# A change to a kernel

A Trainium2 kernel in Tile. Each change is traced through the code before it is run; then its result is given, and at the end why.

## The inputs

From the reference program:

~~~python
D_MODEL = 1024
BATCH = 1
SEQ = 512
DEPTH = 2
DA_HEADS = 4
DA_QK_DIM = 64
DA_V_DIM = 2 * DA_QK_DIM
DA_ROT_DIM = DA_QK_DIM // 4
ROPE_THETA = 500000.0
Q_BLOCK = 128
RET_HEADS = 4
RET_QK_DIM = 32
RET_V_DIM = 2 * RET_QK_DIM
RET_THETA = 10000.0
RET_CHUNK = 128
POOL_GROUPS = 4
POOL_DIM = 64
POOL_WINDOWS = (2, 4, 8, 16)
DA_WIDTH = DA_HEADS * DA_V_DIM
RET_WIDTH = RET_HEADS * RET_V_DIM
POOL_WIDTH = POOL_GROUPS * POOL_DIM
MIX_WIDTH = DA_WIDTH + RET_WIDTH + POOL_WIDTH
SPLIT_SIZES = (DA_HEADS * 2 * DA_QK_DIM, DA_HEADS * 2 * DA_QK_DIM, DA_WIDTH,
               RET_HEADS * RET_QK_DIM, RET_HEADS * RET_QK_DIM, RET_WIDTH, RET_WIDTH,
               POOL_WIDTH)
IN_WIDTH = 2560
D_FF = 2816
CONV_WIDTH = 3
EPS = 1e-6
HEAD_DIM = 64
N_HEADS_TOTAL = D_MODEL // HEAD_DIM
N_SB_HEADS = N_HEADS_TOTAL // 4
DIL_GROUPS = ((128, 1), (512, 4), (2048, 16))
N_DIL_GROUPS = len(DIL_GROUPS)
HEADS_PER_GROUP = (N_HEADS_TOTAL - N_SB_HEADS) // N_DIL_GROUPS
def setup_inputs(seed=0):
    out = dict(first_inputs(seed))
    for name, value in second_inputs(seed + 1).items():
        if name != "x":
            out[name + "_2"] = value
    return out
def setup_inputs(seed=0):
    import zlib
    import numpy as np
    out = dict(_drawn_inputs(seed))
    spreads = {}
    factors = {'norm_ffn1_2': 4.159, 'norm_mix_2': 3.731, 'norm_ffn2_2': 4.237}
    for name, (base, spread) in spreads.items():
        noise = np.random.default_rng([zlib.crc32(name.encode()), seed]).standard_normal(out[name].shape)
        drawn = base * np.exp(spread * noise) if base else spread * noise
        out[name] = __import__('jax').numpy.asarray(drawn.astype(out[name].dtype))
    for name, factor in factors.items():
        out[name] = (out[name] * factor).astype(out[name].dtype)
    return out
~~~

## The kernel

This version passes the check below. Parts that the changes do not touch are left out, as marked.

~~~python
import math
from contextlib import ExitStack
import ml_dtypes
import numpy as np
import concourse.bass as bass
import concourse.tile as tile
from concourse import mybir
from concourse._compat import with_exitstack
F32 = mybir.dt.float32
F32R = mybir.dt.float32r
BF = mybir.dt.bfloat16
AF = mybir.ActivationFunctionType
OP = mybir.AluOpType
AX = mybir.AxisListType.X
L = 2
D = 1024
T = 512
NT = T // 128
KD = D // 128
FF = 2816
KF = FF // 128
EPS = 1e-6
NEG = -1e30
CHUNK = 1024
MM3 = 640
STAGES = [(kind, l) for l in range(L) for kind in ("mix1", "mlp1")]
STAGES += [(kind, l) for l in range(L) for kind in ("ffn1", "mix2", "ffn2")]
MIX_ORDER = (4, 5, 0, 1, 2, 6, 7, 3)
N_CHUNKS = {"mix1": 20 + 8, "mlp1": 2 * KF + KF, "ffn1": 3 * KF, "ffn2": 3 * KF, "mix2": 40 + 4 + 8}
class Stream:
    def __init__(self, nc, raw_pool, split_pool, n_raw, n_split):
        self.nc, self.raw_pool, self.split_pool = nc, raw_pool, split_pool
        self.n_raw, self.n_split = n_raw, n_split
        self.specs, self.raw, self.parts = [], {}, {}
        self.loaded = self.split = self.taken = 0
        self.done = set()
        self.oldest = 0
    def load_ahead(self):
        while self.loaded < len(self.specs) and self.loaded - self.split < self.n_raw:
            t = self.raw_pool.tile([128, CHUNK], F32, name="wraw")
            self.nc.sync.dma_start(t, self.specs[self.loaded])
            self.raw[self.loaded] = t
            self.loaded += 1
    def split_ahead(self):
        while self.split < len(self.specs) and self.split - self.oldest < self.n_split:
            self.load_ahead()
            t = self.raw.pop(self.split)
            hi = self.split_pool.tile([128, CHUNK], F32R, name="whi")
            lo = self.split_pool.tile([128, CHUNK], F32R, name="wlo")
            self.nc.scalar.activation(hi, t, AF.Copy)
            self.nc.vector.tensor_sub(lo, t, hi.bitcast(F32))
            self.parts[self.split] = (hi, lo)
            self.split += 1
            self.load_ahead()
    def take(self):
        i = self.taken
        self.taken += 1
        self.split_ahead()
        return i, self.parts[i]
    def release(self, i):
        self.done.add(i)
        del self.parts[i]
        while self.oldest in self.done:
            self.done.remove(self.oldest)
            self.oldest += 1
        self.split_ahead()
class Background:
    def __init__(self):
        self.work, self.credit = [], 0.0
class Block:
    def __init__(self, tc, ctx, a, out):
        self.tc, self.nc, self.a, self.out = tc, tc.nc, a, out
        pool = lambda name, bufs=1, **kw: ctx.enter_context(tc.tile_pool(name=name, bufs=bufs, **kw))
# ... lines 74 to 87 left out
    def tick(self, ns):
        self.clock += ns
        while self.pending and self.pending[0][0] <= self.clock:
            self.pending.pop(0)[2]()
        self.run_soon()
        for b in (self.bg, self.side):
            b.credit += ns
            while b.work and b.credit > 0:
                b.credit -= self.step(b)
            if not b.work:
                b.credit = min(b.credit, 0.0)
    @staticmethod
    def step(b):
        try:
            return next(b.work[0])
        except StopIteration:
            b.work.pop(0)
            return 0.0
    def after(self, ns, f):
        self.soon.append((self.clock + ns, f))
    def run_soon(self, always=False):
        while self.soon and (always or self.soon[0][0] <= self.clock):
            self.soon.pop(0)[1]()
    def until(self, ready):
        self.forced = True
        while not ready():
            self.run_soon(True)
            for b in (self.bg, self.side):
                if b.work:
                    self.step(b)
        self.forced = False
    def drain(self):
        self.until(lambda: not self.bg.work and not self.side.work)
    def bank(self, tag, name):
        return self.psum.tile([128, 512], F32, name=name, tag=tag)
    def flip(self):
        self.dense_tag = "b" if self.dense_tag == "a" else "a"
    def split_to(self, hi, lo, src):
        self.nc.scalar.activation(hi, src, AF.Copy)
        self.nc.vector.tensor_sub(lo, src, hi.bitcast(F32))
    def rstd(self, out, ss, n):
        w = ss.shape[-1]
        self.nc.gpsimd.tensor_scalar(out, ss, 1.0 / n, EPS, op0=OP.mult, op1=OP.add)
        self.nc.gpsimd.tensor_tensor(out, out, self.mhalf[:, :w], op=OP.pow)
    def load_gain(self, src):
        g = self.gains.tile([128, D], F32, name="gain")
        self.nc.sync.dma_start(g, bass.AP(tensor=src.tensor, offset=src.offset, ap=[[0, 128], [1, D]]))
        return g
    def mm3a(self, ps, w, h, first, last):
        mm = self.nc.tensor.matmul
        mm(ps, w[0], h[0], start=first, stop=False)
        mm(ps, w[0], h[1], start=False, stop=False)
        mm(ps, w[1], h[0], start=False, stop=last)
    def mm3b(self, ps, h, w, first, last):
        mm = self.nc.tensor.matmul
        mm(ps, h[0], w[0], start=first, stop=False)
        mm(ps, h[0], w[1], start=False, stop=False)
        mm(ps, h[1], w[0], start=False, stop=last)
    def square_sum(self, acc, src, scale=1.0):
        s = self.sq.tile([128, 512], BF, name="sqs")
        self.nc.scalar.activation(s, src, AF.Square, scale=scale, accum_out=acc)
    def x_ready(self, t, n, ss):
        self.square_sum(ss[:, n:n + 1], self.X[:, t, n * 512:(n + 1) * 512])
    def new_h(self):
        self.H = (self.keep.tile([128, KD, T], F32R, name="h_hi"), self.keep.tile([128, KD, T], F32R, name="h_lo"))
    def x_rstd(self, ss):
        r = self.small.tile([128, 2], F32, name="rs")
        self.nc.gpsimd.tensor_add(r[:, 0:1], ss[:, 0:1], ss[:, 1:2])
        self.rstd(r[:, 1:2], r[:, 0:1], D)
        return r[:, 1:2]
    def scaled_rows(self, t, r, gain):
        parts = []
        for n in range(2):
            xn = self.small.tile([128, 512], F32, name="xn", bufs=4)
            self.nc.vector.scalar_tensor_tensor(xn, self.X[:, t, n * 512:(n + 1) * 512], r,
                                                gain[:, n * 512:(n + 1) * 512], op0=OP.mult, op1=OP.mult)
            parts.append(xn)
        return parts
    def to_h(self, t, parts, tag):
        nc = self.nc
        for n in range(2):
            p = self.psum.tile([128, 4, 128], F32, name="ph", tag=tag)
            for j in range(4):
                nc.tensor.transpose(p[:, j, :], parts[n][:, j * 128:(j + 1) * 128], self.ident)
            hi = self.H[0][:, 4 * n:4 * n + 4, t * 128:(t + 1) * 128]
            lo = self.H[1][:, 4 * n:4 * n + 4, t * 128:(t + 1) * 128]
            self.split_to(hi, lo, p)
    def later(self, ns, t, f):
        self.pending.append((self.clock + ns, t, f))
        self.pending.sort(key=lambda x: x[0])
    def flush(self, t):
        while True:
            i = next((i for i, x in enumerate(self.pending) if x[1] <= t), None)
            if i is None:
                return
            self.pending.pop(i)[2]()
    def fm(self, evacs, halves=False):
# ... lines 185 to 213 left out
    def fm_block(self, ps, w, c, n):
        for k in range(KD):
            wk = [x[:, k * 128:(k + 1) * 128] for x in w]
            self.mm3a(ps[:, c], wk, [x[:, k, c] for x in self.H], k == 0, k == KD - 1)
            self.tick(MM3 * n / 512)
    def tm(self, nk, width, rows, evac, tag, tail=0, opens=False):
# ... lines 220 to 222 left out
        ps = [self.psum.tile([128, width], F32, name="pb", tag=tag) for _ in range(NT)]
        def one(w, k, t):
            j = k % per
            wk = [x[:, j * width:(j + 1) * width] for x in w]
            self.mm3b(ps[t], rows(k, t), wk, k == 0, k == nk - 1)
            self.tick(MM3 * width / 512)
# ... lines 229 to 251 left out
    def finish(self, nk, rows, gain, scale=None, post=None, final=False):
# ... lines 253 to 256 left out
        ss = [self.small.tile([128, 2], F32, name=f"ss{t}", tag="ss", bufs=8) for t in range(NT)]
        if post is not None:
            y0 = [None] * NT
            ys = [self.small.tile([128, 4], F32, name=f"ys{t}", tag="ss", bufs=8) for t in range(NT)]
        def part0(t, ps):
            if post is None:
                x = self.X[:, t, :512]
                nc.vector.scalar_tensor_tensor(x, ps, scale, x, op0=OP.mult, op1=OP.add)
                self.x_ready(t, 0, ss[t])
            else:
                y0[t] = ps
                self.square_sum(ys[t][:, 0:1], ps)
                nc.vector.tensor_mul(ps, ps, post[:, :512])
        def part1(t, ps):
# ... lines 271 to 278 left out
            def add():
                nc.vector.tensor_mul(ps, ps, post[:, 512:])
                for n, src in ((0, y0[t]), (1, ps)):
                    x = self.X[:, t, n * 512:(n + 1) * 512]
                    nc.vector.scalar_tensor_tensor(x, src, ys[t][:, 3:4], x, op0=OP.mult, op1=OP.add)
                def sums():
                    self.x_ready(t, 0, ss[t])
                    normed(t)
                self.later(1900, t, sums)
            self.later(1200, t, add)
        def normed(t):
            self.x_ready(t, 1, ss[t])
            r = self.x_rstd(ss[t])
            def rows_of_h():
                parts = self.scaled_rows(t, r, gain)
                if final:
                    for n in range(2):
                        nc.sync.dma_start(self.out[0, t * 128:(t + 1) * 128, n * 512:(n + 1) * 512], parts[n])
                else:
                    inside = t < (2 if post is not None else NT - 1)
                    self.later(1800 if inside else math.inf, t, lambda: self.to_h(t, parts, first))
            self.later(2300, t, rows_of_h)
        self.tm(nk, 512, rows, part0, first)
        if not final:
            self.new_h()
        self.tm(nk, 512, rows, part1, last, tail=3 if post is None else 4)
        self.dense_tag = last
        self.n_half = 4
        if final:
            self.flush(NT)
    def begin(self, gain):
# ... lines 310 to 319 left out
        def sums(t):
            ss = self.small.tile([128, 2], F32, name="ss", tag="ss", bufs=8)
            for n in range(2):
                self.x_ready(t, n, ss)
            r[t] = self.x_rstd(ss)
        def scaled(t):
            rows[t] = self.scaled_rows(t, r[t], gain)
        def chain(t):
            sums(t)
            scaled(t)
        def turn(t):
            self.to_h(t, rows.pop(t), "b")
            if t == 1:
                self.st.n_split, self.opened = n_split, 1
        chain(0)
        sums(1)
        n_split, self.st.n_split = self.st.n_split, 2
        self.opened = 0
# ... lines 338 to 344 left out
    def mlp(self, conv, next_gain, final, post=None):
        nc = self.nc
        hid = (self.phase.tile([128, KF, T], F32R, name="hid_hi"), self.phase.tile([128, KF, T], F32R, name="hid_lo"))
        acts = {}
        def put(f, h):
            nc.scalar.activation(hid[0][:, f], h, AF.Copy)
            nc.vector.tensor_sub(hid[1][:, f], h, hid[0][:, f].bitcast(F32))
        def swiglu(i, ps):
            f, up = divmod(i, 2)
            if not up:
                g = self.phase.tile([128, 512], F32, name="act", bufs=3)
                nc.scalar.activation(g, ps, AF.Silu)
                acts[f] = g
            else:
                g = acts.pop(f)
                nc.vector.tensor_mul(g, g, ps)
                put(f, g)
        def conv_gelu(i, ps):
            f, val = divmod(i, 2)
            cw, cb = conv
            c = self.phase.tile([128, 512], F32, name="cv", tag="act", bufs=3)
# ... lines 366 to 369 left out
            if not val:
                nc.scalar.activation(c, c, AF.Gelu_apprx_tanh)
                acts[f] = c
            else:
                g = acts.pop(f)
                nc.gpsimd.tensor_mul(g, g, c)
                put(f, g)
        e = [lambda ps, i=i: (conv_gelu if conv else swiglu)(i, ps) for i in range(2 * KF)]
        self.fm(e[:4], halves=True)
        self.fm(e[4:])
# ... lines 380 to 382 left out
    def mlp1(self, l, next_gain, final):
        nc, a = self.nc, self.a
        cw = self.phase.tile([128, 3, 2 * KF], F32, name="cw")
        cb = self.phase.tile([128, 2 * KF + 12], F32, name="cb")[:, :2 * KF]
        nc.sync.dma_start(cw, a["conv_w"][l])
        nc.sync.dma_start(cb, a["conv_b"][l])
        post = a["norm_mlp_post"][l]
        self.mlp((cw, cb), next_gain, final, post)
    def ffn(self, l, next_gain, final):
        self.mlp(None, next_gain, final)
    def scratch(self, name):
        return self.phase.tile([128, 512], F32, name=name, tag="scr", bufs=self.n_scr)
    def spare(self, name):
        return self.small.tile([128, 512], F32, name=name, tag="xn", bufs=4)
    def rope(self, out, ps, mask, cos, sin):
        nc = self.nc
        sh = self.scratch("sh")
        nc.vector.stream_shuffle(sh, ps, mask)
        nc.vector.tensor_mul(out, ps, cos)
        nc.gpsimd.tensor_mul(sh, sh, sin)
        nc.gpsimd.tensor_add(out, out, sh)
    ROPE16 = [i ^ 8 if i < 16 else i for i in range(32)]
    ROPE32 = [i ^ 16 for i in range(32)]
    def fm_parts(self, tag, bufs):
        return [self.phase.tile([128, T], F32R, name=f"{tag}_{s}", tag=tag, bufs=bufs) for s in ("hi", "lo")]
    def other_tag(self):
        self.bg_tag = "b" if self.dense_tag == "a" else "a"
    def load_masks(self, n):
        consts = BF_CONSTS[:n]
        w = sum(n for _, n in consts)
        t = self.phase.tile([128, w], BF, name="masks")
        self.nc.gpsimd.dma_start(t, self.a["c_bf"][:, :w])
        at = 0
        for name, width in consts:
            setattr(self, name, t[:, at:at + width])
            at += width
        return t
    def mix1(self, l, next_gain, final):
        nc, a, ph = self.nc, self.a, self.phase
        self.n_scr = 10
        self.other_tag()
        lam_init = 0.8 - 0.6 * math.exp(-0.3 * l)
        load = nc.sync.dma_start
        rope_da = ph.tile([128, 2, T], F32, name="rope_da")
        load(rope_da, a["c_rope16"])
        rope_da = rope_da[:, 0], rope_da[:, 1]
        lams = self.scratch("lams")[:, :256].rearrange("p (a d) -> p a d", a=4)
        s = a["lambdas"][l]
        load(lams, bass.AP(tensor=s.tensor, offset=s.offset, ap=[[0, 128], [64, 4], [1, 64]]))
        v_da = ph.tile([128, NT, 512], F32, name="v_da")
        vg = ph.tile([128, NT, 512], F32, name="vg")
        mix = {None: None}
        self.mix_tiles = [self.fm_parts("mix", 16)]
        small = ph.tile([128, 56], F32, name="small")
        cols, lam, share = small[:, :8], small[:, 8:16], small[:, 16:50].rearrange("p (c n) -> p c n", c=2)
        load(cols, a["mix_cols"][l])
        pw = ph.tile([128, 2, 128], F32, name="pw")
        rope_q, rope_k = [], []
        def late_loads():
            load = nc.gpsimd.dma_start
            self.load_masks(3)
            for src, tabs in (("c_rope_rq", rope_q), ("c_rope_rk", rope_k)):
                for j in range(2):
                    tabs.append(self.spare(src[2:] + str(j)))
                    load(tabs[j], a[src][:, j])
            nc.gpsimd.memset(pw, 0.0)
            for s in range(2):
                p = slice(64 * s, 64 * s + 64)
                load(pw[p, :, p], a["pool_w"][l, p])
            load(share, a["c_share"])
        post = a["norm_mix_post"][l]
        neglam = lam[:, 5:6]
        def lambdas():
            nc.vector.tensor_mul(lams[:, 0], lams[:, 0], lams[:, 1])
            nc.vector.tensor_mul(lams[:, 2], lams[:, 2], lams[:, 3])
            nc.vector.reduce_sum(lam[:, 0:1], lams[:, 0], axis=AX)
            nc.vector.reduce_sum(lam[:, 1:2], lams[:, 2], axis=AX)
            nc.scalar.activation(lam[:, 2:4], lam[:, 0:2], AF.Exp)
            nc.vector.tensor_sub(lam[:, 4:5], lam[:, 3:4], lam[:, 2:3])
            nc.vector.tensor_scalar(lam[:, 5:6], lam[:, 4:5], -lam_init, None, op0=OP.add)
            nc.vector.tensor_scalar(cols[:, 0:1], cols[:, 0:1], 1.0 - lam_init, None, op0=OP.mult)
        fm, u = {}, {}
        new_fm = lambda name, dt=F32: ph.tile([128, T], dt, name="fm" + name, tag="fm", bufs=10)
        def to_fm(name, mask, tab):
            def evac(ps):
                fm[name] = new_fm(name)
                self.rope(fm[name], ps, mask, *tab)
            return evac
        def to_parts(name, free):
            def evac(ps):
                raw = self.scratch("raw")
                self.rope(raw, ps, self.ROPE16, *rope_da)
                def split():
                    self.until(lambda: free in mix)
                    fm[name] = new_fm(name + "h", F32R), new_fm(name + "l", F32R)
                    self.split_to(*fm[name], raw)
                    fm[name, "at"] = self.clock
                self.after(4500, split)
            return evac
        def to_u(c):
            def evac(ps):
                self.until(lambda: ("scored", 1) in mix)
                u[c] = new_fm(f"u{c}")
                nc.scalar.activation(u[c], ps, AF.Copy)
            return evac
        def to_tm(dst):
            def evac(t, ps):
                nc.scalar.activation(dst[:, t], ps, AF.Copy)
            return evac
        h_rows = lambda k, t: [x[:, k, t * 128:(t + 1) * 128] for x in self.H]
# ... lines 493 to 495 left out
        def to_vg(t, ps):
            nc.scalar.activation(vg[:, t, :256], ps[:, :256], AF.Copy)
            nc.scalar.activation(vg[:, t, 256:], ps[:, 256:], AF.Silu)
        self.tm(KD, 512, h_rows, to_vg, dense, tail=4, opens=True)
# ... lines 500 to 511 left out
        def rows(k, t):
            k = MIX_ORDER[k]
            self.until(lambda: k in mix)
            return [x[:, t * 128:(t + 1) * 128] for x in mix[k]]
        self.finish(KD, rows, next_gain, post=post, final=final)
    def new_mix(self):
        return self.mix_tiles.pop() if self.mix_tiles else self.fm_parts("mix", 16)
    def diff_attention(self, fm, v, neglam, gcol, mix):
        nc = self.nc
        units = [(h, t) for h in range(4) for t in range(NT)]
        raw, e, at, rec, o, oms = {}, {}, {}, {}, {}, {}
        def scores(h, t):
            n = 128 * (t + 1)
            q, k = fm[f"q{h}"], fm[f"k{h}"]
            if t == 0:
                rec[h] = self.small.tile([128, NT, 2], F32, name="rec", bufs=4)
            st = self.small.tile([128, 8], F32, name="st")
            es = [(self.bank(self.bg_tag, "psc"), self.scratch("e")) for _ in range(2)]
            for ps, _ in es:
                nc.tensor.matmul(ps[:, n - 128:n], self.ident_bf, self.causal_qk, start=True, stop=False,
                                 skip_group_check=True)
            for j, (a, b) in enumerate(((0, 0), (0, 1), (1, 0))):
                for m, (ps, _) in enumerate(es):
                    p = slice(64 * m, 64 * m + 64)
                    nc.tensor.matmul(ps[:, :n], q[a][p, n - 128:n], k[b][p, :n], start=False, stop=j == 2,
                                     skip_group_check=True)
            for m, (ps, _) in enumerate(es):
                nc.vector.reduce_max(st[:, m:m + 1], ps[:, :n], axis=AX, negate=True)
            nc.vector.tensor_scalar(st[:, 2:4], st[:, 0:2], 0.125, None, op0=OP.mult)
            for m in range(2):
                ps, x = es[m]
                nc.scalar.activation(x[:, :n], ps[:, :n], AF.Exp, bias=st[:, 2 + m:3 + m], scale=0.125,
                                     accum_out=st[:, 4 + m:5 + m])
            raw[h, t] = es, st
            if t == NT - 1:
                mix["scored", h] = True
        def weigh(h, t):
            n = 128 * (t + 1)
            es, st = raw.pop((h, t))
            r = rec[h][:, t]
            nc.vector.reciprocal(r, st[:, 4:6])
            nc.vector.scalar_tensor_tensor(st[:, 6:7], r[:, 1:2], st[:, 4:5], neglam, op0=OP.mult, op1=OP.mult)
            x0, x1 = es[0][1], es[1][1]
            nc.vector.scalar_tensor_tensor(x0[:, :n], x1[:, :n], st[:, 6:7], x0[:, :n], op0=OP.mult, op1=OP.add)
            e[h, t] = x0
        def turn(h, t):
            n = 128 * (t + 1)
            x = e.pop((h, t))
            ps = self.bank(self.bg_tag, "pat")
            for b in range(t + 1):
                nc.tensor.transpose(ps[:, b * 128:(b + 1) * 128], x[:, b * 128:(b + 1) * 128], self.ident)
            y = self.scratch("at")
            nc.scalar.activation(y[:, :n], ps[:, :n], AF.Copy)
            at[h, t] = y
        def values(h, t):
            y = at.pop((h, t))
            if t == 0:
                o[h] = self.psum.tile([128, NT, 128], F32, name="po", tag=self.bg_tag)
                oms[h] = self.small.tile([128, 3, NT], F32, name="oms")
# ... lines 571 to 573 left out
            s = self.sq.tile([128, 512], BF, name="sqs")
# ... lines 575 to 578 left out
        def norm(h):
            m = oms.pop(h)
            nc.vector.tensor_mul(m[:, 2], m[:, 1], rec[h][:, :, 0])
            x = self.scratch("on").rearrange("p (t d) -> p t d", t=NT)
            nc.vector.tensor_mul(x, o.pop(h), m[:, 2, :, None].to_broadcast([128, NT, 128]))
            return x
        def store(h, x):
            ps = self.bank(self.bg_tag, "pot")
            for t in range(NT):
                nc.tensor.transpose(ps[:, t * 128:(t + 1) * 128], x[:, t], self.ident)
            mix[h] = self.new_mix()
            self.split_scaled(mix[h], ps, gcol)
# ... lines 591 to 612 left out
    def split_scaled(self, dst, ps, col):
        nc = self.nc
        nc.scalar.activation(dst[0], ps, AF.Identity, bias=0.0, scale=col)
        nc.vector.scalar_tensor_tensor(dst[1], ps, col, dst[0].bitcast(F32), op0=OP.mult, op1=OP.subtract)
    def retention(self, fm, vg, gcols, mix):
        nc = self.nc
        mm = nc.tensor.matmul
        q, k = fm["qr"], fm["kr"]
        yield 4000
        sg = vg[:, :, 256:]
        kt = self.scratch("kt")
        ps = self.bank(self.bg_tag, "pkt")
        for b in range(NT):
            nc.tensor.transpose(ps[:, b * 128:(b + 1) * 128], k[:, b * 128:(b + 1) * 128], self.ident)
        nc.scalar.activation(kt, ps, AF.Copy)
        yield 1500
        sd = []
        for h in range(4):
            p = slice(32 * h, 32 * h + 32)
            ps = self.psum.tile([128, NT, 128], F32, name="prs", tag=self.bg_tag)
            for b in range(NT):
                c = slice(b * 128, (b + 1) * 128)
                mm(ps[:, b], k[p, c], q[p, c], start=True, stop=True)
            x = self.spare("sd").rearrange("p (b t) -> p b t", b=NT)
            nc.vector.tensor_mul(x, ps, self.keep_kq[:, None, :].to_broadcast([128, NT, 128]))
# ... lines 638 to 640 left out
        for t in range(NT - 1):
            pst = self.psum.tile([128, 4, 64], F32, name="pst", tag=self.bg_tag)
            mm(pst, kt[:, t * 128:(t + 1) * 128], vg[:, t, :256], start=True, stop=True)
            x = self.phase.tile([128, 4, 64], F32, name="state", bufs=3)
            nc.gpsimd.memset(x, 0.0)
            for h in range(4):
                p = slice(32 * h, 32 * h + 32)
                if t:
                    nc.vector.tensor_add(x[p, h], state[t - 1][p, h], pst[p, h])
                else:
                    nc.vector.tensor_copy(x[p, h], pst[p, h])
            state.append(x)
            yield 1500
        xs = []
        for j in range(2):
            o = self.psum.tile([128, 2, 4, 64], F32, name="pr", tag=self.bg_tag)
            for t in (2 * j, 2 * j + 1):
                for h in range(4):
                    mm(o[:, t % 2, h], sd[h][:, t], vg[:, t, h * 64:(h + 1) * 64],
                       start=t % 2 == 0 and h == 0, stop=t == 0, skip_group_check=True)
                if t > 0:
                    mm(o[:, t % 2], q[:, t * 128:(t + 1) * 128], state[t - 1], start=False, stop=True,
                       skip_group_check=True)
            ps = o.rearrange("p t h d -> p (t h) d")
            st = self.small.tile([128, 4, 8], F32, name="rst", bufs=2)
            nc.vector.reduce_sum(st[:, 0], ps, axis=AX, negate=True)
            nc.vector.tensor_scalar(st[:, 1], st[:, 0], 1.0 / 64, None, op0=OP.mult)
            x = self.scratch("rc").rearrange("p (g d) -> p g d", g=8)
            nc.vector.tensor_add(x, ps, st[:, 1, :, None].to_broadcast([128, 8, 64]))
            s = self.scratch("rsq").rearrange("p (g d) -> p g d", g=8)
            nc.gpsimd.tensor_mul(s, x, x)
            nc.vector.reduce_sum(st[:, 2], s, axis=AX)
            self.rstd(st[:, 3], st[:, 2], 64)
            nc.gpsimd.tensor_mul(s.rearrange("p (t h) d -> p t (h d)", t=2), x.rearrange("p (t h) d -> p t (h d)", t=2),
                                 sg[:, 2 * j:2 * j + 2])
            y = self.scratch("rn").rearrange("p (g d) -> p g d", g=8)
            nc.gpsimd.tensor_mul(y, s, st[:, 3, :, None].to_broadcast([128, 8, 64]))
            xs.append(y)
            if j == 1:
                mix["ret"] = True
            yield 2500
        yield 5000
        for c in range(2):
            ps = self.bank(self.bg_tag, "prt")
            for t in range(NT):
                src = xs[t // 2][:, 4 * (t % 2) + 2 * c:4 * (t % 2) + 2 * c + 2]
                nc.tensor.transpose(ps[:, t * 128:(t + 1) * 128], src.rearrange("p h d -> p (h d)"), self.ident)
            parts = self.new_mix()
            self.split_scaled(parts, ps, gcols[:, c:c + 1])
            mix[4 + c] = parts
            yield 1000
    def pooling(self, u, share, pw, gcols, mix):
        nc = self.nc
        upper = slice(64, 128)
        pooled = {}
        for c in (1, 0):
            x = u[c]
            for n in (1, 2, 4, 8)[:2 + 2 * c]:
                last = n == 2 * 4 ** c
                p = upper if last else slice(0, 128)
                y = self.scratch("pl")
                if last:
                    nc.scalar.activation(y[:64], x[:64], AF.Copy)
                nc.vector.tensor_copy(y[p, :n], x[p, :n])
                nc.gpsimd.tensor_add(y[p, n:], x[p, n:], x[p, :T - n])
                x = y
                yield 1200
            s = share[:, c]
            nc.vector.tensor_mul(x[:, :16], x[:, :16], s[:, :16])
            nc.vector.tensor_sub(x[:, :16], x[:, :16], u[c][:, :16])
            nc.vector.scalar_tensor_tensor(x[:, 16:], x[:, 16:], s[:, 16:17], u[c][:, 16:], op0=OP.mult, op1=OP.subtract)
            pooled[c] = x
            yield 600
        for c in (1, 0):
            ps = self.bank(self.bg_tag, "ppy")
            nc.tensor.matmul(ps, pw[:, c], pooled[c], start=True, stop=True)
            parts = self.new_mix()
            self.split_scaled(parts, ps, gcols[:, c:c + 1])
            mix[6 + c] = parts
            yield 1500
    def mix2(self, l, next_gain, final):
        nc, a, ph = self.nc, self.a, self.phase
        self.n_scr = 9
        load = nc.gpsimd.dma_start
        masks = self.load_masks(len(BF_CONSTS))
        self.window_kq3 = masks[:, 384:768]
        self.other_tag()
        tri = ph.tile([128, 2, 128], F32R, name="tri")
        x = self.scratch("ld_tri")[:, :256].rearrange("p (a b) -> p a b", a=2)
        load(x, a["c_tri"])
        nc.vector.tensor_copy(tri, x)
        self.neg_tri, self.neg_ones = tri[:, 0], tri[:, 1]
        rope = ph.tile([128, 2, T], F32, name="rope")
        load(rope, a["c_rope16"])
        nc.scalar.preload_act_table_set("natural_log_exp_and_others")
        v = ph.tile([128, NT, 6, 3, 64], F32, name="v")
        nc.gpsimd.memset(v[:, :, :, 1], 1.0)
        v_sb = ph.tile([128, NT, 256], F32, name="v_sb")
        fm = {}
        new_fm = lambda name, dt=F32: ph.tile([128, T], dt, name="fm" + name, tag="fm", bufs=24)
        self.two = lambda name: (new_fm(name + "h", F32R), new_fm(name + "l", F32R))
        def dil(name):
            g = int(name[1]) // 2
            turned = lambda x: x.rearrange("p (i r) -> p i r", r=4) if g else x
            grouped = lambda x: x.rearrange("p (r i) -> p i r", r=4) if g else x
            def evac(ps):
                raw = new_fm("raw")
                self.rope(raw, ps, self.ROPE16, rope[:, 0], rope[:, 1])
                def split():
                    parts = self.two(name)
                    self.split_to(*[grouped(x) for x in parts], turned(raw))
                    fm[name] = parts
                    fm["at"] = self.clock
                self.after(5500, split)
            return evac
        def gate(j):
            def evac(ps):
                fm[f"g{j}"] = new_fm("g")
                nc.scalar.activation(fm[f"g{j}"], ps, AF.Sigmoid)
                for n in range(3 * (j - 12), 3 * (j - 11)):
                    nc.scalar.activation(fm[f"g{n}"], fm[f"g{n}"], AF.Sigmoid)
            return evac
        def plain(name, scale):
            def evac(ps):
                fm[name] = new_fm(name)
                nc.scalar.activation(fm[name], ps, AF.Copy, scale=scale)
            return evac
        def v_rows(g):
            def rows(k, t):
                return [self.tokens(x[:, k], g, t) for x in self.H]
            return rows
        def heads(ps):
            return ps.rearrange("p (a b d) -> p a b d", b=2, d=64)
        def to_v0_vsb(t, ps):
            nc.scalar.activation(v[:, t, 0:2, 0::2], heads(ps[:, :256]), AF.Copy)
            nc.scalar.activation(v_sb[:, t], ps[:, 256:], AF.Copy)
            fm["v", t] = True
        def to_v12(t, ps):
            nc.scalar.activation(v[:, t, 2:6, 0::2], heads(ps), AF.Copy)
            fm["w", t] = True
        o_dil, o_sb = {}, {}
        tag = self.dense_tag
        self.fm([plain("sq0", 0.125), plain("sk0", 1.0), plain("sq1", 0.125), plain("sk1", 1.0)], halves=True)
        self.bg.work.append(self.stick(fm, v_sb, o_sb))
        self.tm(KD, 512, v_rows(0), to_v0_vsb, tag, tail=1)
        self.fm([dil(n) for n in ("q0", "q2", "q4", "k0", "k2", "k4")])
        self.bg.work.append(self.dilated(0, fm, v, o_dil))
        self.tm(KD, 512, v_rows(1), to_v12, tag, tail=1)
        self.fm([dil(n) for n in ("q1", "q3", "q5", "k1", "k3", "k5")])
        self.bg.work.append(self.dilated(1, fm, v, o_dil))
        self.fm([plain(f"g{j}", 1.0) for j in range(12)])
        self.drain()
        self.fm([gate(j) for j in range(12, 16)])
        y, sums = [], []
        def split_sum():
            y.append(self.two("y"))
            self.split_to(*y[-1], sums.pop(0))
        for c in range(4):
            i, w = self.st.take()
            for j in range(2):
                n = 2 * c + j
                acc = []
                for s, src in enumerate((o_dil, o_sb)):
                    ps = self.bank(tag, "pp")
                    for k in range(2):
                        q = ((j * 2 + s) * 2 + k) * 128
                        self.mm3a(ps, [x[:, q:q + 128] for x in w], src[k], k == 0, k == 1)
                    g = fm.pop(f"g{8 * s + n}")
                    nc.vector.tensor_mul(g, g, ps)
                    acc.append(g)
                nc.gpsimd.tensor_add(acc[0], acc[0], acc[1])
                sums.append(acc[0])
                if n > 0:
                    split_sum()
            self.st.release(i)
# ... lines 816 to 820 left out
    def tokens(x, g, t):
        return x[:, t::4] if g else x[:, t * 128:(t + 1) * 128]
    def dilated(self, half, fm, v, o_dil):
        nc = self.nc
        mm = lambda out, lhsT, rhs, start=True, stop=True: nc.tensor.matmul(out, lhsT, rhs, start=start, stop=stop,
                                                                            skip_group_check=True)
        names = [f"{a}{2 * g + half}" for a in "qk" for g in range(3)]
        rows = [slice(64 * s, 64 * s + 64) for s in range(2)]
        pair = self.window_kq[:, None, :].to_broadcast([128, 2, 256])
        while any(n not in fm for n in names):
# ... lines 831 to 833 left out
        mx = [self.small.tile([128, 3, 4], F32, name="mx", bufs=2) for _ in range(2)]
        def scored(ps, g, key, query):
            q, k = fm[f"q{2 * g + half}"], fm[f"k{2 * g + half}"]
            for j, (a, b) in enumerate(((0, 0), (0, 1), (1, 0))):
                for s, p in enumerate(rows):
                    mm(ps[s], k[a][p, key], q[b][p, query], j == 0, j == 2)
        def near(i):
            ps = [self.bank(self.bg_tag, "pst") for _ in rows]
            for b in (2 * i, 2 * i + 1):
                n = min(256, T - b * 128)
                at = (b % 2) * 256
                scored([x[:, at:at + n] for x in ps], 0, slice(b * 128, (b + 1) * 128), slice(b * 128, b * 128 + n))
            xs = []
            for s in range(2):
                x = self.scratch("es")
                if i == 0:
                    f = lambda a: a.rearrange("p (a b) -> p a b", a=2)
                    nc.vector.tensor_add(f(x), f(ps[s]), pair)
                else:
                    nc.vector.tensor_add(x[:, :384], ps[s][:, :384], self.window_kq3)
                xs.append(x)
            return xs
        def far(g, mask):
            ps = [self.psum.tile([128, 4, 128], F32, name="pst", tag=self.bg_tag) for _ in rows]
            for t in range(NT):
                c = slice(t * 128, (t + 1) * 128)
                scored([x[:, t] for x in ps], g, c, c)
            xs = []
            for s in range(2):
                x = self.scratch("es").rearrange("p (t i) -> p t i", t=4)
                nc.vector.tensor_add(x, ps[s], mask[:, None, :].to_broadcast([128, 4, 128]))
                xs.append(x)
            return xs
        def turned(blocks):
            ps = self.bank(self.bg_tag, "pm")
            for i, x in enumerate(blocks):
                nc.tensor.transpose(ps[:, i * 128:(i + 1) * 128], x, self.ident)
            return ps
        def far_max(s, g, x):
            ps = turned([x[:, t] for t in range(NT)])
            nc.vector.reduce_max(mx[s][:, g], ps.rearrange("p (t i) -> p t i", t=4), axis=AX)
        def maxima(s, g):
            ps = self.bank(self.bg_tag, "pmt")
            for t in range(NT):
                nc.tensor.transpose(self.tokens(ps, g, t), mx[s][:, g, t:t + 1].to_broadcast([128, 128]), self.ident)
            return ps
# ... lines 880 to 894 left out
        m = [self.spare("m") for _ in range(2)]
        of = lambda s, b, i: (x0 if b < 2 else x3)[s][:, (b % 2) * 256 + i * 128:(b % 2) * 256 + (i + 1) * 128]
        for s in range(2):
            ps = turned([of(s, 0, 1), of(s, 1, 0), of(s, 1, 1), of(s, 2, 0)])
# ... lines 899 to 903 left out
        for s in range(2):
            nc.scalar.activation(m[s], maxima(s, 1), AF.Copy)
        yield 1800
        for s in range(2):
            nc.vector.tensor_max(m[s], m[s], maxima(s, 0))
        yield 900
        tiles = []
        for s in range(2):
            mt = m[s].rearrange("p (i t) -> p t i", t=4)
            tiles.append([])
            for g, x in ((1, x1[s]), (2, x2[s])):
                nc.vector.tensor_sub(x, x, mt)
                nc.scalar.activation(x, x, AF.Exp, scale=0.125)
                tiles[s].append([(x[:, t], t, g, None) for t in range(NT)])
            for x, bs in ((x0[s], (0, 1)), (x3[s], (2, 3))):
                n = 0
                tiles[s].append([])
                for b in bs:
                    w = min(256, T - b * 128)
                    nc.vector.tensor_sub(x[:, n:n + w], x[:, n:n + w], m[s][:, b * 128:b * 128 + w])
                    tiles[s][-1].append((x[:, n:n + w], b, 0, slice(b * 128, b * 128 + w)))
                    n += w
                nc.scalar.activation(x[:, :n], x[:, :n], AF.Exp, scale=0.125)
            yield 2500
        while ("w", NT - 1) not in fm:
            yield 300
        den, num = self.spare("den"), self.spare("num")
        for s, p in enumerate(rows):
            po = self.bank(self.bg_tag, "pod")
            for i, tile_ in enumerate(tiles[s]):
                for j, (x, t, g, cols) in enumerate(tile_):
                    one = v[:, t, 2 * g + half, s:s + 2].rearrange("p a d -> p (a d)")
                    dst = po[:, cols] if g == 0 else self.tokens(po, g, t)
                    mm(dst, one, x, i == j == 0, True)
                yield 900
            nc.vector.tensor_copy(den[p], po[rows[1 - s]])
            nc.scalar.activation(num[p], po[p], AF.Copy)
            yield 600
        nc.vector.reciprocal(den, den)
        nc.vector.tensor_mul(num, num, den)
        o_dil[half] = self.two("od")
        self.split_to(*o_dil[half], num)
        yield 3500
    def stick(self, fm, v, o_sb):
        nc = self.nc
        mm = lambda out, lhsT, rhs, first: nc.tensor.matmul(out, lhsT, rhs, start=first, stop=True,
                                                            skip_group_check=True)
        part = lambda: self.phase.tile([128, T], F32R, name="ab", tag="scr", bufs=self.n_scr)
        def split(xs):
            got = []
            for x in xs:
                n = x.shape[-1]
                hi = part()
                nc.scalar.activation(hi[:, :n], x, AF.Copy)
                got.append((hi[:, :n], hi[:, n:2 * n] if 2 * n <= T else part()[:, :n]))
            yield 1300
            for x, (hi, lo) in zip(xs, got):
                nc.vector.tensor_sub(lo, x, hi.bitcast(F32))
            return got
        def stacked(h, wait):
            c, s = divmod(h, 2)
            p, other = slice(64 * s, 64 * s + 64), slice(64 - 64 * s, 128 - 64 * s)
            q, k = fm[f"sq{c}"][p], fm[f"sk{c}"][p]
            qh, ql, both = part(), part(), part()
            for to in (p, other):
                nc.scalar.activation(qh[to], q, AF.Copy)
            nc.scalar.activation(both[p], k, AF.Copy)
            yield wait
            for to in (p, other):
                nc.vector.tensor_sub(ql[to], q, qh[p].bitcast(F32))
            nc.vector.tensor_sub(both[other], k, both[p].bitcast(F32))
            return both, (qh, ql)
        ready = yield from stacked(0, 1500)
        yield 2500
        for h in range(4):
            c, s = divmod(h, 2)
            p = slice(64 * s, 64 * s + 64)
            k, qs = ready
            banks = [self.bank(self.bg_tag, "pz") for _ in range(3)]
            z = [banks[0], banks[1][:, :384], banks[2][:, :256], banks[2][:, 256:384]]
            for b in range(NT):
                mm(z[b][:, :128], self.ident_bf, self.strict_kq, b < 3)
                for q in qs:
                    mm(z[b], k[:, b * 128:(b + 1) * 128], q[:, b * 128:], False)
            x0, x1, x2 = [self.spare(f"sp{i}") for i in range(3)]
            sp = [x0, x1[:, :384], x2[:, :256], x1[:, 384:]]
            yield 700
            for b in range(NT):
                x = sp[b]
                nc.scalar.activation(x, z[b], AF.Abs)
                nc.scalar.activation(x, x, AF.Exp, scale=-1.0)
                nc.scalar.activation(x, x, AF.Ln, bias=1.0)
                yield 1200
                nc.vector.scalar_tensor_tensor(x, z[b], 0.0, x, op0=OP.max, op1=OP.add)
            yield 600
            parts = yield from split([sp[0], x1, sp[2]])
            parts.append([x[:, 384:] for x in parts[1]])
            parts[1] = [x[:, :384] for x in parts[1]]
            nc.vector.tensor_add(sp[2][:, 128:], sp[2][:, 128:], sp[3])
            nc.vector.tensor_add(sp[1][:, 128:], sp[1][:, 128:], sp[2])
            yield 1300
            past = yield from split([sp[1], sp[2]])
            yield 1300
            for b in range(NT):
                for x in parts[b]:
                    mm(z[b], self.neg_tri, x, False)
            for x in parts[3]:
                mm(z[2][:, 128:], self.neg_ones, x, False)
            yield 1000
            for b in range(2):
                for x in past[b]:
                    mm(z[b][:, 128:], self.neg_ones, x, False)
            w = []
            for b in range(NT):
                n = T - 128 * b
                x = self.scratch("sw")
                nc.scalar.activation(x[:, :n], z[b], AF.Exp)
                w.append(x[:, :n])
            yield 1500
            if h < 3:
                ready = yield from stacked(h + 1, 1500)
            yield 1500
            while ("v", NT - 1) not in fm:
                yield 300
            if s == 0:
                po = self.bank(self.bg_tag, "pos")
            for b in range(NT):
                mm(po[p, b * 128:], v[:, b, h * 64:(h + 1) * 64], w[b], b == 0)
            if s == 1:
                o_sb[c] = self.two("os")
                self.split_to(*o_sb[c], po)
            yield 1000
GAIN = {"mix1": "norm_mix_pre", "mlp1": "norm_mlp_pre", "ffn1": "norm_ffn1_2", "mix2": "norm_mix_2", "ffn2": "norm_ffn2_2"}
@with_exitstack
def body(ctx, tc, a, out, stages):
    nc = tc.nc
    B = Block(tc, ctx, a, out)
    for kind, l in stages:
        B.st.specs += [a["w_" + kind][l, i] for i in range(N_CHUNKS[kind])]
    B.ident = B.const.tile([128, 128], F32, name="ident")
    nc.sync.dma_start(B.ident, a["c_ident"])
    B.mhalf = B.const.tile([128, 32], F32, name="mhalf")
    nc.vector.memset(B.mhalf, -0.5)
    B.X = B.const.tile([128, NT, D], F32, name="X")
    gains = [a[GAIN[kind]][l] for kind, l in stages] + [a["norm_final_2"]]
    B.begin(gains[0])
    for i, (kind, l) in enumerate(stages):
        with tc.tile_pool(name=f"ph{i}", bufs=1) as B.phase:
            f = B.ffn if kind in ("ffn1", "ffn2") else getattr(B, kind)
            f(l, gains[i + 1], i == len(stages) - 1)
BF_CONSTS = [("ident_bf", 128), ("causal_qk", 128), ("keep_kq", 128), ("window_kq", 256), ("causal_kq", 128),
             ("resid_kq", 128), ("strict_kq", 128)]
def constants():
    c = {}
    i = np.arange(128)
    c["c_ident"] = np.eye(128, dtype=np.float32)
    q, k = i[:, None], i[None, :]
    masked = lambda ok: np.where(ok, 0.0, NEG)
    causal = masked(k <= q)
    resid = masked((k <= q) & (k % 4 == q % 4))
    window_t = np.concatenate([causal.T, masked(k >= q).T], axis=1)
    strict_t = masked(k < q).T
    c["c_bf"] = np.concatenate([np.eye(128), causal, (k <= q).T, window_t, causal.T, resid.T, strict_t],
                               axis=1).astype(ml_dtypes.bfloat16)
    c["c_tri"] = np.stack([-(q >= k).astype(np.float32), -np.ones((128, 128), np.float32)], axis=1)
    def rope(head, rot, theta):
        half = rot // 2
        inv = np.float32(theta) ** (-np.arange(0, rot, 2, dtype=np.float32) / np.float32(rot))
        ang = (np.arange(T, dtype=np.float32)[None, :] * inv.astype(np.float32)[:, None]).astype(np.float32)
        cos, sin = np.cos(ang.astype(np.float64)), np.sin(ang.astype(np.float64))
        tab = np.zeros((128, 2, T))
        tab[:, 0] = 1.0
        for p in range(128):
            d = p % head
            if d < rot:
                tab[p, 0] = cos[d % half]
                tab[p, 1] = -sin[d % half] if d < half else sin[d % half]
        return tab.astype(np.float32)
    c["c_rope16"] = rope(64, 16, 500000.0)
# ... lines 1083 to 1087 left out
    share = np.zeros((128, 2, 17))
    for g, w in enumerate((2, 4, 8, 16)):
        share[64 * (g % 2):64 * (g % 2) + 64, g // 2] = 1.0 / np.minimum(np.arange(1, 18), w)
    c["c_share"] = share.astype(np.float32)
    return c
def tiles_a(w):
    n = w.shape[2] // 128
    return w.reshape(L, KD, 128, n, 128).transpose(0, 3, 2, 1, 4).reshape(L, n, 128, CHUNK)
def tiles_b(w, width):
    per = CHUNK // width
    k, n = w.shape[1] // (128 * per), w.shape[2] // width
    return w.reshape(L, k, per, 128, n, width).transpose(0, 4, 1, 3, 2, 5).reshape(L, n * k, 128, CHUNK)
def arrange(inp):
# ... lines 1101 to 1111 left out
    def pairs(g, u):
        return np.stack([tiles_a(g), tiles_a(u)], axis=2).reshape(L, 2 * KF, 128, CHUNK)
# ... lines 1114 to 1129 left out
    for n in range(24, 40):
        take(n)
    both = np.stack([inp["w_proj_dil_2"], inp["w_proj_sb_2"]], axis=1).reshape(L, 2, 2, 128, 4, 2, 128)
    order.append(both.transpose(0, 4, 3, 5, 1, 2, 6).reshape(L, 4, 128, CHUNK))
    a["w_mix2"] = np.concatenate(order + [tiles_b(inp["w_out_2"], 512)], axis=1)
    cw = inp["conv_w"].reshape(L, 3, 2, KF, 128).transpose(0, 4, 1, 3, 2)
# ... lines 1136 to 1147 left out
def kernel(**inputs):
    import concourse.bacc as bacc
    from concourse.bass_utils import run_bass_kernel_spmd
    arrays = arrange({k: np.asarray(v) for k, v in inputs.items()})
    nc = bacc.Bacc("TRN2", target_bir_lowering=False, num_devices=1)
    a = {name: nc.dram_tensor(name, x.shape, mybir.dt.from_np(x.dtype), kind="ExternalInput").ap()
         for name, x in arrays.items()}
    out = nc.dram_tensor("out", (1, T, D), F32, kind="ExternalOutput").ap()
    with tile.TileContext(nc) as tc:
        body(tc, a, out, STAGES)
    r = run_bass_kernel_spmd(nc, [arrays], core_ids=[0])
    return r.results[0]["out"]
~~~

## The check

Each version is built for the chip and then run in the instruction-level simulator with its race detector on. The run must end, and the outputs must be finite and agree with the reference within bounds. A version can fail by a data race, a semaphore race, a deadlock, NaN or inf, wrong values, a read of memory that it has not written, or a refusal by the build. The simulator fills memory that was never written with NaN and refuses most reads of bytes that still belong to an earlier tile. Tile gives a tile its slot at its first write; tiles of one tag take their slots in the order in which the code first writes them, while other ready work may be reordered; a deadlock over slots is found when the kernel is built.

## Change 1, to the kernel above

~~~diff
--- before.py
+++ after.py
@@ -735,9 +735,10 @@
         nc.scalar.preload_act_table_set("natural_log_exp_and_others")
         v = ph.tile([128, NT, 6, 3, 64], F32, name="v")
         nc.gpsimd.memset(v[:, :, :, 1], 1.0)
-        v_sb = ph.tile([128, NT, 256], F32, name="v_sb")
+        v_sb = {}
         fm = {}
         new_fm = lambda name, dt=F32: ph.tile([128, T], dt, name="fm" + name, tag="fm", bufs=24)
+        self.two_sums = lambda: new_fm("sums")
         self.two = lambda name: (new_fm(name + "h", F32R), new_fm(name + "l", F32R))
         def dil(name):
             g = int(name[1]) // 2
@@ -773,7 +774,11 @@
             return ps.rearrange("p (a b d) -> p a b d", b=2, d=64)
         def to_v0_vsb(t, ps):
             nc.scalar.activation(v[:, t, 0:2, 0::2], heads(ps[:, :256]), AF.Copy)
-            nc.scalar.activation(v_sb[:, t], ps[:, 256:], AF.Copy)
+            x = new_fm("vs", F32R).rearrange("p (h a d) -> p h a d", h=4, a=2)
+            src = ps[:, 256:].rearrange("p (h d) -> p h d", h=4)
+            nc.scalar.activation(x[:, :, 0], src, AF.Copy)
+            nc.vector.tensor_sub(x[:, :, 1], src, x[:, :, 0].bitcast(F32))
+            v_sb[t] = x
             fm["v", t] = True
         def to_v12(t, ps):
             nc.scalar.activation(v[:, t, 2:6, 0::2], heads(ps), AF.Copy)
@@ -956,7 +961,7 @@
                 hi = part()
                 nc.scalar.activation(hi[:, :n], x, AF.Copy)
                 got.append((hi[:, :n], hi[:, n:2 * n] if 2 * n <= T else part()[:, :n]))
-            yield 1300
+            yield 1800
             for x, (hi, lo) in zip(xs, got):
                 nc.vector.tensor_sub(lo, x, hi.bitcast(F32))
             return got
@@ -1001,9 +1006,9 @@
             parts[1] = [x[:, :384] for x in parts[1]]
             nc.vector.tensor_add(sp[2][:, 128:], sp[2][:, 128:], sp[3])
             nc.vector.tensor_add(sp[1][:, 128:], sp[1][:, 128:], sp[2])
-            yield 1300
+            yield 2500
             past = yield from split([sp[1], sp[2]])
-            yield 1300
+            yield 2000
             for b in range(NT):
                 for x in parts[b]:
                     mm(z[b], self.neg_tri, x, False)
@@ -1013,26 +1018,42 @@
             for b in range(2):
                 for x in past[b]:
                     mm(z[b][:, 128:], self.neg_ones, x, False)
-            w = []
+            xs = [self.scratch("sw") for _ in range(3)]
+            w = [xs[0], xs[1][:, :384], xs[2][:, :256], xs[1][:, 384:]]
             for b in range(NT):
-                n = T - 128 * b
-                x = self.scratch("sw")
-                nc.scalar.activation(x[:, :n], z[b], AF.Exp)
-                w.append(x[:, :n])
+                nc.scalar.activation(w[b], z[b], AF.Exp)
+            yield 1300
+            hi, lo = [part() for _ in range(3)], [part() for _ in range(2)]
+            lo.append(hi[2][:, 256:])
+            for i, n in enumerate((512, 512, 256)):
+                nc.scalar.activation(hi[i][:, :n], xs[i][:, :n], AF.Copy)
             yield 1500
-            if h < 3:
-                ready = yield from stacked(h + 1, 1500)
+            for i, n in enumerate((512, 512, 256)):
+                nc.vector.tensor_sub(lo[i], xs[i][:, :n], hi[i][:, :n].bitcast(F32))
+            w = [[x[0], x[1][:, :384], x[2][:, :256], x[1][:, 384:]] for x in (hi, lo)]
             yield 1500
             while ("v", NT - 1) not in fm:
                 yield 300
+            po = self.bank(self.bg_tag, "pos")
+            for b in range(NT):
+                both = v[b][:, h].rearrange("p a d -> p (a d)")
+                for i in range(2):
+                    mm(po[:, b * 128:], both, w[i][b], i == b == 0)
+            if h < 3:
+                ready = yield from stacked(h + 1, 1300)
+            else:
+                yield 700
             if s == 0:
-                po = self.bank(self.bg_tag, "pos")
-            for b in range(NT):
-                mm(po[p, b * 128:], v[:, b, h * 64:(h + 1) * 64], w[b], b == 0)
+                sums = self.two_sums()
+            other = slice(64 - 64 * s, 128 - 64 * s)
+            nc.scalar.activation(sums[p], po[other], AF.Copy)
+            yield 700
+            nc.vector.tensor_add(sums[p], sums[p], po[p])
             if s == 1:
+                yield 700
                 o_sb[c] = self.two("os")
-                self.split_to(*o_sb[c], po)
-            yield 1000
+                self.split_to(*o_sb[c], sums)
+            yield 700
 GAIN = {"mix1": "norm_mix_pre", "mlp1": "norm_mlp_pre", "ffn1": "norm_ffn1_2", "mix2": "norm_mix_2", "ffn2": "norm_ffn2_2"}
 @with_exitstack
 def body(ctx, tc, a, out, stages):
~~~

### Trace

1. Hunks in order.
   - `v_sb` stops being a [128, NT, 256] F32 tile (4096 bytes per partition) and becomes a dict. `two_sums` hands out one F32 tile of tag "fm" (24 slots).
   - `to_v0_vsb` writes one F32R [128, 512] "fm" tile per t, seen as (h, a, d) = (4, 2, 64).
   - Three yields in `stick` grow.
   - The weights move from four "sw" tiles to three, then to `hi` (3) and `lo` (2) tiles of tag "scr" (9 slots).
   - `po` becomes one bank per head, 128 partitions wide. `stacked(h + 1)` moves after the value matmuls. `sums` gathers both halves and is split into `o_sb[c]`.

2. Layout of the value tile. 4·2·64 = 512 matches the tile. `src` is `ps[:, 256:]` as (4, 64), and `x[:, :, 0]` has the same shape. ScalarE writes the hi part. VectorE then subtracts with one PSUM input and one SBUF input, which is legal. `v[b][:, h]` gives (a, d), and its rearrangement is 128 contiguous columns: hi in 0:64, lo in 64:128. Both parts are written under dtype F32R, and `bitcast(F32)` on a sliced view already occurs in `put` and `to_h`.

3. Is each `v_sb[t]` set before `v[b]` is read? It is set one line ahead of `fm["v", t] = True`, and `while ("v", NT - 1) not in fm` stands before the matmuls. The four evacuations of `tm` run for t = 0..3. Closed by that loop.

4. Widths of the weights. `w` = xs[0] 512, xs[1][:, :384], xs[2][:, :256], xs[1][:, 384:] 128. `z[b]` has widths 512, 384, 256, 128, so every exp fits and columns 0:512, 0:512, 0:256 of xs are all written. `hi[i][:, :n]` copies exactly those. `lo[0]`, `lo[1]` are 512 wide; `lo[2]` is `hi[2][:, 256:]`, 256 wide, disjoint from `hi[2][:, :256]`. In the new `w`, x[2][:, :256] is legal for both. No unwritten column is read.

5. Accumulation. `i == b == 0` is true only for i = 0, b = 0, so one start clears the bank on all four quadrants and writes all 512 columns. The next, (i=1, b=0), adds; b=1 adds at 128:, b=2 at 256:, b=3 at 384:. The PSUM page of the Trainium skill says a matmul without `first_mm` adds where the bit is set, and every column is set after the first. Stationary and moving operands are both F32R. Output rows 0:64 hold hi(v)·w and rows 64:128 hold lo(v)·w, with w = hi + lo.

6. Recombination. s = 0: `sums[0:64]` copies `po[64:128]`, then adds `po[0:64]`. s = 1: `sums[64:128]` copies `po[0:64]`, then adds `po[64:128]`. Both give the full product on the rows the head used before. The shifted copy has a 64-aligned start, like `den[p]` from `po[rows[1 - s]]`. The add has one SBUF and one PSUM input. All 128 rows of `sums` are written before the split at s = 1. Values hold, with both operands now split to hi and lo.

7. PSUM tag. A head takes three "pz" banks and one "pos", and an old `po` is freed by its add. `bank` uses `bg_tag`; its slot count is in the left-out `__init__`. The old head pair also held three "pz" beside a live `po`, so the peak is unchanged.

8. Tag "scr", 9 slots. `stacked` holds 3, the first split takes 5 (2+2+1), the second 3 (2+1). The z matmuls free the stacked tiles, and the later matmuls free the 8. Then 3 "sw" + 5 = 8. `stacked(h + 1)` is now written after the subtractions and value matmuls that free those, so 3 more fit. One rope `sh` may be alive beside 8: total 9. The question is whether an `sh` can be stuck on a "fm" slot.

9. Tag "fm" timeline, clock 0 at the first `tm`. `fm_block` is 8·640 = 5120 ns, `tm` 20480. Main: dil half 0 from 20480 to 51200, `tm` to 71680, half 1 to 102400, plain g after. `stick`: 4000, then about 22200, 22900, 22200, 22300, ending near 93600 (73700 before).
   At 20480 live: sq0, sk0, sq1, sk1, four vs = 8. `sums` at 24800; sq0, sk0 go with `stacked(1)`. Near 56700: sq1, sk1, four vs, two os, twelve parts = 20.
   At 76800: four vs, sums, two os, twelve parts = 19, plus a raw = 20.

10. Middle trip. At 87420 live are 19, q1's two parts, two raws = 23, and q3 asks for two: 25 against 24. Does this lock? The slot comes from a vs tile, whose last reader is head 3's value matmul, written near 90800. That matmul needs `hi`/`lo` of "scr" and a background bank, no "fm" slot. The next raw with its `sh` comes at 92160, after those scratch tiles in order. Other ready work may pass the waiting write, so head 3 ends and frees four slots. Even one stuck `sh` would leave 8 scratch slots; two stuck would need a slip of about 9 µs.

11. Half 0 later than before. Near 97660 live: four os, twelve half-0 parts, six half-1 parts, two raws = 24, and k1 wants two. These wait on `far(1)` in `dilated(0)`, written after 93600. Only k5's `sh` (102400) can be stuck, and 8 scratch slots remain for the eight "es" tiles. The `far(1)` matmuls free q2, k2 (four tiles), which unlocks k1 and then k5's raw. Lines 831 to 833, possibly a further wait, are left out; even if `dilated(0)` starts after 107900, only that one `sh` is held, since `plain` takes no scratch.

12. Tail. If eight g tiles precede od: 4 + 12 + 8 = 24, and `od` waits for half-1 parts. Their readers in `dilated(1)` need "es" tiles and banks that `dilated(0)`'s matmuls and copies have already freed, not `od`; the spare tiles are asked for after scoring. At the gates: 16 g + 4 os + 4 od = 24, exactly full, as before the change.

13. Names, space and ordering. `self.two_sums` is set in `mix2` before `stick` is stepped. SBUF shrinks by 4096 bytes, and no pool grows. All accesses go through tiles, so no manual wait is lost.

14. Weighing. No wrong index, unwritten read or illegal operand was found. The riskiest new thing is the pressure on "fm" near 87420, closed by head 3's value matmuls needing no "fm" slot. A slot deadlock through the later `dilated(0)` is the residual risk. The forecast is a pass.

Verdict before the run: it passes the check (chance of passing: 83 in 100).

### Result

The version deadlocked.

~~~text
DeadlockException: Deadlock detected!
Tile fmq3l_12806 (needed by I-12808, InstTensorTensor from kernel.py::127) is waiting for a slot of tag 'fm' of pool 'ph5' (bufs=24); all of that tag's slots are held by fmk0h_12322, fmk0l_12323, fmk2h_12400, fmk2l_12401, fmk4h_12451, fmk4l_12452, fmosh_12340, fmosl_12341, fmq0h_12131, fmq0l_12132, fmq1h_12741, fmq1l_12742, fmq2h_12186, fmq2l_12187, fmq3h_12805, fmq4h_12244, fmq4l_12245, fmraw_12725, fmraw_12789, fmsums_12594, fmvs_11928, fmvs_11938, fmvs_11958, fmvs_11985.
Tile wraw_12861 (needed by I-12862, InstDMACopy from kernel.py::41) is waiting for a slot of tag 'wraw' (without tag= or offset=, a tile's tag is its name) of pool 'wraw' (bufs=3); all of that tag's slots are held by wraw_12679, wraw_12735, wraw_12799.
If the tiles on a line above must be live at the same time, raise bufs= for their tag or give some of them another tag.
  line 1177, in kernel: with tile.TileContext(nc) as tc:
~~~

## Trying a fix

Step 10 counted this very demand, 25 of tag "fm" against 24: I-12808 is `split_to` writing q3's low half while four `vs` and `sums` are held. Its release argument fails: head 3's `lo` subtractions are written later on VectorE. `wraw_12861` likewise follows a weight subtraction behind I-12808. Capacity can cover this wait.

~~~diff
--- before.py
+++ after.py
@@ -738,6 +738,6 @@
         v_sb = {}
         fm = {}
-        new_fm = lambda name, dt=F32: ph.tile([128, T], dt, name="fm" + name, tag="fm", bufs=24)
-        self.two_sums = lambda: new_fm("sums")
+        new_fm = lambda name, dt=F32: ph.tile([128, T], dt, name="fm" + name, tag="fm", bufs=26)
+        self.two_sums = lambda: self.spare("sums")
         self.two = lambda name: (new_fm(name + "h", F32R), new_fm(name + "l", F32R))
         def dil(name):
~~~

Two more slots cost 4096 bytes, exactly what `v_sb` gave back. With `sums` in "xn", q3 needs 24 of 26, and q5 needs 26 even before the `vs` tiles go. "xn" has four slots for three `sp` tiles and `sums`. After head 3, k1 needs 26; k3 would need 28 unless `dilated(0)` has freed a query-key group. Its left-out wait is the main risk; a pass is likelier. Chance of passing: 77 in 100.

The patched version passed the check.

The run confirms that the two changed lines together end the slot deadlock; it tests neither alone, and the patched version was not run on a chip. They cure the fault by capacity, with the change's arithmetic and pacing kept. Given up are the 4096 bytes saved and a spare "xn" slot. k3's demand of 28 still rests on `dilated(0)` freeing tiles in time. Lines 831 to 833, which may hold a further wait, and lines 880 to 894, where `near` must be called, are left out, so "Its left-out wait" is a guess.

## Why change 1 failed

A tag's slot comes free only after the last use, read or write, of the tile in it, so a demand above `bufs` is safe only if those uses can run past the waiting write. Before the change the values lay in `v_sb`, outside "fm", and by the trace's clock `stick` ended near 73700, before half 1's first raw at 76800. Moving long-lived tiles into "fm" and lengthening `stick` removed both protections.

On a chip. The build stops while the instructions are being ordered, so no program exists and nothing reaches a chip.

The trace in hindsight. Step 10 reached the exact state, "25 against 24", and then dismissed it: "Other ready work may pass the waiting write, so head 3 ends and frees four slots." It checked that head 3 needs no "fm" slot, but not its VectorE instructions. Between the q3 split and the release stands `nc.vector.tensor_sub(lo[i], xs[i][:, :n], ...)`, on the same engine as the `tensor_sub` that waits. That some work may be reordered was taken as a guarantee that this work would be.

The order of writing, readable in the code and the trace's own clock, showed the danger before the run. Step 11 closes its own 24 plus 2 in the same way, through `far(1)`, which its count takes as written after the request (the lines that decide this are left out); the patched version meets it with 26. Step 12 closes its wait for `od` likewise, through readers in `dilated(1)` that are written later. Step 14 repeats the closing of step 10. The counts in steps 9 and 10 and the 4096 bytes of step 13 stand.

To carry over. When a change moves long-lived tiles into a shared tag or slows a paced generator, count live tiles at each request in written order; if a request exceeds `bufs` and its releasing reads are written later, treat it as a deadlock unless their whole chain, including same-engine work, is shown to run past the waiting write.
